# A change to a kernel

A Trainium2 kernel in Tile. Each change is traced through the code before it is run; then its result is given, and at the end why.

## The inputs

From the reference program:

~~~python
D_MODEL = 1024
BATCH = 1
SEQ = 128
DEPTH = 1
DEC_BATCH = 1
DEC_SEQ = 512
PAST_LEN = 128
GRID_W = 64
N_FOURIER_GROUPS = 4
FOURIER_GROUP_W = 128
D_FOURIER = N_FOURIER_GROUPS * FOURIER_GROUP_W
N_HEADS = 4
DK_HEAD = 128
DV_HEAD = 256
DK_TOT = N_HEADS * DK_HEAD
DV_TOT = N_HEADS * DV_HEAD
GATE_RANK = 16
GATE_TEMP = 16.0
CHUNK = 32
D_FF = 2816
N_MOD = 9
RMS_EPS = 1e-6
POS_BASE = 10000.0
IN_COLS = D_FOURIER + 2 * DK_TOT + 2 * DV_TOT + 2 * GATE_RANK + 2 * D_MODEL
kernel_name = "hybrid_fnet_gla_macaron_dit_step"
_drawn_inputs = setup_inputs
def setup_inputs(seed: int = 0) -> dict:
    key = jax.random.key(seed)
    ks = jax.random.split(key, 32)
    L, D = DEPTH, D_MODEL
    def nrm(k, shape, scale):
        return jax.random.normal(k, shape, jnp.float32) * scale
    def gain(k, shape):
        return 1.0 + 0.02 * jax.random.normal(k, shape, jnp.float32)
    st_shape = (DEC_BATCH, L, N_HEADS, DK_HEAD, DV_HEAD)
    return {
        "x_prompt": nrm(ks[0], (BATCH, SEQ, D), 1.0),
        "x_sample": nrm(ks[1], (DEC_BATCH, DEC_SEQ, D), 1.0),
        "state_gla_fwd": nrm(ks[2], st_shape, 1.0),
        "state_gla_bwd": nrm(ks[3], st_shape, 1.0),
        "c": nrm(ks[4], (DEC_BATCH, D), 1.0),
        "c_ctx": nrm(ks[5], (D,), 1.0),
        "w_ada": nrm(ks[6], (L, D, N_MOD * D), D ** -0.5),
        "b_ada": nrm(ks[7], (L, N_MOD * D), 0.02),
        "norm_ffn1": gain(ks[8], (L, D)),
        "w_ffn1_gate": nrm(ks[9], (L, D, D_FF), D ** -0.5),
        "w_ffn1_up": nrm(ks[10], (L, D, D_FF), D ** -0.5),
        "w_ffn1_down": nrm(ks[11], (L, D_FF, D), D_FF ** -0.5),
        "norm_mix": gain(ks[12], (L, D)),
        "w_in": nrm(ks[13], (L, D, IN_COLS), D ** -0.5),
        "w_alpha_fwd": nrm(ks[14], (L, GATE_RANK, DK_TOT), GATE_RANK ** -0.5),
        "b_alpha_fwd": nrm(ks[15], (L, DK_TOT), 0.1),
        "w_alpha_bwd": nrm(ks[16], (L, GATE_RANK, DK_TOT), GATE_RANK ** -0.5),
        "b_alpha_bwd": nrm(ks[17], (L, DK_TOT), 0.1),
        "gla_norm": gain(ks[18], (L, DV_TOT)),
        "w_proj_fourier": nrm(ks[19], (L, D_FOURIER, D), D_FOURIER ** -0.5),
        "w_proj_gla": nrm(ks[20], (L, DV_TOT, D), DV_TOT ** -0.5),
        "w_out": nrm(ks[21], (L, D, D), D ** -0.5),
        "norm_ffn2": gain(ks[22], (L, D)),
        "w_ffn2_gate": nrm(ks[23], (L, D, D_FF), D ** -0.5),
        "w_ffn2_up": nrm(ks[24], (L, D, D_FF), D ** -0.5),
        "w_ffn2_down": nrm(ks[25], (L, D_FF, D), D_FF ** -0.5),
        "final_norm": gain(ks[26], (D,)),
    }
def setup_inputs(seed=0):
    import zlib
    import numpy as np
    out = dict(_drawn_inputs(seed))
    spreads = {}
    factors = {'state_gla_fwd': 58.955,
     'state_gla_bwd': 49.054,
     'norm_ffn1': 6.811,
     'norm_mix': 3.625,
     'gla_norm': 34.552,
     'norm_ffn2': 20.63,
     'final_norm': 7.837,
     'b_alpha_bwd': 2.691}
    for name, (base, spread) in spreads.items():
        noise = np.random.default_rng([zlib.crc32(name.encode()), seed]).standard_normal(out[name].shape)
        drawn = base * np.exp(spread * noise) if base else spread * noise
        out[name] = __import__('jax').numpy.asarray(drawn.astype(out[name].dtype))
    for name, factor in factors.items():
        out[name] = (out[name] * factor).astype(out[name].dtype)
    return out
~~~

## The kernel

This version passes the check below. Parts that the changes do not touch are left out, as marked.

~~~python
from contextlib import ExitStack, nullcontext
import concourse.bass as bass
import concourse.tile as tile
from concourse import mybir
from concourse._compat import with_exitstack
F32 = mybir.dt.float32
F32R = mybir.dt.float32r
U32 = mybir.dt.uint32
AF = mybir.ActivationFunctionType
ALU = mybir.AluOpType
P = 128
D = 1024
KD = 8
NL = 512
NC = 128
N = NL + NC
NH = N // 2
TT = N // P
DFF = 2816
H = 4
DV = 256
EPS = 1e-6
C_F, C_Q, C_K, C_V, C_R, C_A, C_G = 0, 512, 1024, 1536, 2560, 3584, 3616
NPAGES = 26
NBLK = 10
M1, M2 = 2, 4
PARTS = (4, 6, 6, 6)
@with_exitstack
def trunk_kernel(ctx: ExitStack, tc: tile.TileContext, I, O):
    nc = tc.nc
    V, S, G, T, SP = nc.vector, nc.scalar, nc.gpsimd, nc.tensor, nc.sync
    const = ctx.enter_context(tc.tile_pool(name="const", bufs=1))
    pgs = ctx.enter_context(tc.tile_pool(name="pgs", bufs=NPAGES))
    wraw = ctx.enter_context(tc.tile_pool(name="wraw", bufs=2))
    wspl = ctx.enter_context(tc.tile_pool(name="wspl", bufs=NBLK))
    small = ctx.enter_context(tc.tile_pool(name="small", bufs=2))
    pssm = ctx.enter_context(tc.tile_pool(name="pssm", bufs=2, space=bass.MemoryType.PSUM))
    banks = ctx.enter_context(ExitStack())
    ppool = {}
    def psum(wide):
        banks.close()
        ppool.clear()
        uid[0] += 1
        for name, n in (("mm", 2), ("sc", 1)) if wide else (("pb", 6),):
            ppool[name] = banks.enter_context(tc.tile_pool(name=f"{name}{uid[0]}", bufs=n, space=bass.MemoryType.PSUM))
    dpool = ctx.enter_context(tc.tile_pool(name="dpool", bufs=1, space=bass.MemoryType.DRAM))
    uid = [0]
    psum(True)
    def pin(start):
        last = {}
        for i in nc.cur_bb.bb.instructions[start:]:
            prev = last.get(i.engine)
            if prev is not None:
                tc.add_manual_dep(i, prev, mybir.DependencyInfo(mybir.DependencyClass.NoSync,
                                                                mybir.DependencyReason.DATA), reason="pin")
            last[i.engine] = i.name
    def mark():
        return len(nc.cur_bb.bb.instructions)
    def page(dt=F32):
        uid[0] += 1
        return pgs.tile([P, 2, N], dt, tag="pg", name=f"pg{uid[0]}")
    def mm_ps():
        uid[0] += 1
        return ppool["mm"].tile([P, 2, 512], F32, tag="mm", name=f"mm{uid[0]}")
    def sc_ps():
        uid[0] += 1
        return ppool["sc"].tile([P, 2, 512], F32, tag="sc", name=f"sc{uid[0]}")
    def pb_ps():
        uid[0] += 1
        return ppool["pb"].tile([P, 512], F32, tag="pb", name=f"pb{uid[0]}")
    def out_ps():
        return [pb_ps(), pb_ps()] if "pb" in ppool else mm_ps()
    def bank(ps, hf):
        return ps[hf] if isinstance(ps, list) else ps[:, hf, :]
    def sm_ps():
        uid[0] += 1
        return pssm.tile([P, 512], F32, tag="sm", name=f"sm{uid[0]}")
    def sm_tile(shape, tag, dt=F32):
        uid[0] += 1
        return small.tile(shape, dt, tag=tag, name=f"{tag}{uid[0]}")
    def load(w, r0, nk, c0, cols):
        uid[0] += 1
        raw = wraw.tile([P, 2048], F32, tag="wraw", name=f"wraw{uid[0]}")
        v = raw[:, 0:nk * cols].rearrange("p (k c) -> p k c", k=nk)
        SP.dma_start(out=v, in_=w[r0:r0 + nk * P, c0:c0 + cols].rearrange("(k p) c -> p k c", p=P))
        return v
    def split(hi, lo, src, eng=V):
        S.activation(out=hi, in_=src, func=AF.Copy)
        eng.tensor_tensor(out=lo, in0=src, in1=hi.bitcast(F32), op=ALU.subtract)
    def block():
        uid[0] += 1
        return wspl.tile([P, 2, 512], F32R, tag="wspl", name=f"wspl{uid[0]}")
    def wsplit(src, new=block, room=512):
        nk, cols = src.shape[1], src.shape[2]
        per = room // cols
        his, los = [], []
        for k in range(0, nk, per):
            n = min(per, nk - k)
            t = new()
            hi = t[:, 0, 0:n * cols].rearrange("p (k c) -> p k c", k=n)
            lo = t[:, 1, 0:n * cols].rearrange("p (k c) -> p k c", k=n)
            split(hi, lo, src[:, k:k + n, :])
            his += [hi[:, i, :] for i in range(n)]
            los += [lo[:, i, :] for i in range(n)]
        return his, los
    def gemm_part(ps, w, acts, k, hf, nk):
        for ti, (a, b) in enumerate(((0, 0), (0, 1), (1, 0))):
            T.matmul(out=bank(ps, hf)[:, 0:NH], lhsT=w[a][k], rhs=acts[k][:, b, hf * NH:(hf + 1) * NH],
                     start=(k == 0 and ti == 0), stop=(k == nk - 1 and ti == 2))
    def gemm_w(ps, w, acts, hfs=(0, 1)):
        nk = len(acts)
        for k in range(nk):
            for ti, (a, b) in enumerate(((0, 0), (0, 1), (1, 0))):
                for hf in hfs:
                    T.matmul(out=bank(ps, hf)[:, 0:NH], lhsT=w[a][k], rhs=acts[k][:, b, hf * NH:(hf + 1) * NH],
                             start=(k == 0 and ti == 0), stop=(k == nk - 1 and ti == 2))
    def gemm_group(pss, ws, acts, hfs, hooks):
        nk = KD
        for k in range(nk):
            for ps, w in zip(pss, ws):
                for h in hfs:
                    gemm_part(ps, w, acts, k, h, nk)
            if k in hooks:
                hooks[k]()
    def ps_flat(ps):
        return ps[:, :, 0:NH]
    def halves(ap):
        return ap.rearrange("p (h n) -> p h n", h=2)
    def mm3(out, lhs, rhs, start=True, stop=True):
        T.matmul(out=out, lhsT=lhs[0], rhs=rhs[0], start=start, stop=False)
        T.matmul(out=out, lhsT=lhs[0], rhs=rhs[1], start=False, stop=False)
        T.matmul(out=out, lhsT=lhs[1], rhs=rhs[0], start=False, stop=stop)
    ident = const.tile([P, P + 1], F32, name="ident")
    SP.dma_start(out=ident, in_=I["k_id"])
# ... lines 135 to 147 left out
    vecT = const.tile([P, 128], F32, name="vecT")
    V.tensor_copy(vecT[:, 0:r], ps[:, 0:r])
    cs = const.tile([P, KD, 32], F32, name="cs")
# ... lines 151 to 153 left out
    negh = const.tile([P, 8], F32, name="negh")
    V.memset(negh, -0.5)
    eps = const.tile([P, 1], F32, name="eps")
    V.memset(eps, EPS)
    mod = const.tile([P, 9, KD, 2], F32, name="mod")
    def ada_load(i, t0=0, nt=KD):
        cols = nt * P
        kp = D // cols
        out = []
        for k0 in range(0, KD, kp):
            raw = page().rearrange("p a n -> p (a n)")[:, 0:D].rearrange("p (k c) -> p k c", k=kp)
            SP.dma_start(out=raw, in_=I["w_ada"][k0 * P:(k0 + kp) * P, i * D + t0 * P:i * D + t0 * P + cols]
                         .rearrange("(k p) c -> p k c", p=P))
            out += [raw[:, k, :] for k in range(kp)]
        return out
    def ada(i, raws, t0=0, nt=KD):
        ada_post(ada_mm(raws, nt), i, t0, nt)
    def ada_mm(raws, nt):
        ps = sm_ps()
        for k in range(KD):
            ada_step(ps, k, raws[k], nt)
        return ps
    def ada_step(ps, k, raw, nt):
        wv = raw.rearrange("p (t j c) -> p j t c", j=4, c=32)
        for j in range(4):
            T.matmul(out=ps[32 * j:32 * j + 32, 0:nt * 32].rearrange("p (t c) -> p t c", c=32),
                     lhsT=cs[:, k, :], rhs=wv[:, j], start=(k == 0), stop=(k == KD - 1), tile_position=(0, 32 * j))
    def ada_post(ps, i, t0, nt):
        tmp = sm_tile([P, KD * 32], "junk")
        V.transpose(out=tmp[:, 0:nt * 32], in_=ps[:, 0:nt * 32])
        c0 = vr["b_ada"] + i * KD + t0
        V.tensor_tensor(out=mod[:, i, t0:t0 + nt, :], in0=tmp[:, 0:nt * 32].rearrange("p (t c) -> p t c", c=32)[:, :, 0:2],
                        in1=vecT[:, c0:c0 + nt].unsqueeze(2).broadcast_to([P, nt, 2]), op=ALU.add)
    gsc = {}
    def make_gsc(stage, norm, t0=0, nt=KD):
        if stage not in gsc:
            gsc[stage] = const.tile([P, KD, 2], F32, name=f"gsc{stage}")
        c0 = vr[norm] + t0
        g = vecT[:, c0:c0 + nt].unsqueeze(2).broadcast_to([P, nt, 2])
        V.scalar_tensor_tensor(out=gsc[stage][:, t0:t0 + nt], in0=mod[:, 3 * stage + 1, t0:t0 + nt], scalar=1.0, in1=g,
                               op0=ALU.add, op1=ALU.mult)
# ... lines 195 to 199 left out
    X = [xpg[k // 2][:, k % 2, :] for k in range(KD)]
# ... lines 201 to 207 left out
    def tok_turn(t):
        ps = mm_ps().rearrange("p a (k n) -> p (a k) n", n=P)
        for k in range(KD):
            T.transpose(out=ps[:, k, :], in_=xin[t][:, k * P:(k + 1) * P], identity=ident)
        return ps
# ... lines 213 to 229 left out
    def tok_fold(t):
        sq = xin[t].rearrange("p (k n) -> p k n", k=KD)
        if t == 4:
            V.tensor_tensor(out=sq[:, 0:4], in0=sq[:, 0:4], in1=sq[:, 4:8], op=ALU.add)
        V.tensor_tensor(out=sq[:, 0:2], in0=sq[:, 0:2], in1=sq[:, 2:4], op=ALU.add)
        V.tensor_tensor(out=sq[:, 0], in0=sq[:, 0], in1=sq[:, 1], op=ALU.add)
    def tok_stats(ts):
        n = len(ts)
        ps = sm_ps()
        for i, t in enumerate(ts):
            sq = xin[t].rearrange("p (k n) -> p k n", k=KD)
            T.matmul(out=ps[:, i:i + 1], lhsT=sq[:, 0, :], rhs=ones1, start=True, stop=True)
        ms = sm_tile([P, 8], "ms")
        S.activation(out=ms[:, 0:n], in_=ps[:, 0:n], func=AF.Identity, scale=1.0 / D, bias=eps)
        rs = sm_tile([P, 8], "rs")
        G.tensor_tensor(out=rs[:, 0:n], in0=ms[:, 0:n], in1=negh[:, 0:n], op=ALU.pow)
        return rs
    def tok_widen(rs, n):
        rb = sm_tile([P, N], "g")[:, 0:n * P].rearrange("p (t c) -> p t c", t=n)
        V.tensor_copy(rb, rs[:, 0:n].unsqueeze(2).broadcast_to([P, n, P]))
        return rb
    def tok_spread(rb, n, dst):
        ps = sm_ps()
        for i in range(n):
            T.matmul(out=ps[:, i * P:(i + 1) * P], lhsT=rb[:, i, :], rhs=ident, start=True, stop=True)
        S.activation(out=dst, in_=ps[:, 0:n * P], func=AF.Copy)
    GB = 64
    NG = NH // GB
    HSEG = (((0, 0, NH),), ((0, NH, NL), (1, NL, N)))
    class Norm:
        def __init__(self, stage, full=False):
            self.stage, self.F = stage, [] if full else None
            self.acc = page()
            self.hs = []
            self.rs = [None, None]
        def add(self, X, k, hf):
            a, b = hf * NH, (hf + 1) * NH
            if k == 0:
                S.activation(out=self.acc[:, 0, a:b], in_=X[k][:, a:b], func=AF.Square)
            else:
                sq = sm_tile([P, NH], "sqh")
                S.activation(out=sq, in_=X[k][:, a:b], func=AF.Square)
                V.tensor_tensor(out=self.acc[:, 0, a:b], in0=self.acc[:, 0, a:b], in1=sq, op=ALU.add)
        def stats(self, hf):
            a = hf * NH
            ps = sm_ps()
            for g in range(NG):
                T.matmul(out=ps[0:GB, g:g + 1], lhsT=self.acc[:, 0, a + g * GB:a + (g + 1) * GB], rhs=ones1,
                         start=True, stop=True)
            ms = sm_tile([P, 8], "ms")
            V.tensor_scalar(out=ms[0:GB, 0:NG], in0=ps[0:GB, 0:NG], scalar1=1.0 / D, scalar2=EPS,
                            op0=ALU.mult, op1=ALU.add)
            self.rs[hf] = sm_tile([P, 8], "rs")
            G.tensor_tensor(out=self.rs[hf][0:GB, 0:NG], in0=ms[0:GB, 0:NG], in1=negh[0:GB, 0:NG], op=ALU.pow)
        def spread(self, hf):
            rb = sm_tile([P, N], "t")[0:GB, 0:NG * P].rearrange("p (g c) -> p g c", g=NG)
            V.tensor_copy(rb, self.rs[hf][0:GB, 0:NG].unsqueeze(2).broadcast_to([GB, NG, P]))
            self.R = sm_ps()
            for g in range(NG):
                T.matmul(out=self.R[:, g * GB:(g + 1) * GB], lhsT=rb[:, g, :], rhs=ident[0:GB, 0:GB], start=True, stop=True)
        def apply(self, X, hf, ks=range(KD)):
            g, sh = gsc[self.stage], mod[:, 3 * self.stage]
            for k in ks:
                if len(self.hs) <= k:
                    self.hs.append(page(F32R))
                    if self.F is not None and k < KD // 2:
                        self.F.append(page())
                h = self.hs[k]
                t = sm_tile([P, NH], "hn")
                for r, a, b in HSEG[hf]:
                    o = a - hf * NH
                    V.scalar_tensor_tensor(out=t[:, o:o + b - a], in0=X[k][:, a:b], scalar=g[:, k, r:r + 1],
                                           in1=self.R[:, o:o + b - a], op0=ALU.mult, op1=ALU.mult)
                    S.activation(out=h[:, 0, a:b], in_=t[:, o:o + b - a], func=AF.Identity, bias=sh[:, k, r:r + 1])
                if self.F is not None:
                    f = self.F[k % (KD // 2)][:, k // (KD // 2), :]
                    for r, a, b in HSEG[hf]:
                        o = a - hf * NH
                        S.activation(out=f[:, a:b], in_=t[:, o:o + b - a], func=AF.Identity, bias=sh[:, k, r:r + 1])
                for r, a, b in HSEG[hf]:
                    o = a - hf * NH
                    V.scalar_tensor_tensor(out=h[:, 1, a:b], in0=t[:, o:o + b - a], scalar=sh[:, k, r:r + 1],
                                           in1=h[:, 0, a:b].bitcast(F32), op0=ALU.add, op1=ALU.subtract)
    def add_gated(ps, gate, X, k, hf):
        for r, a, b in HSEG[hf]:
            o = a - hf * NH
            V.scalar_tensor_tensor(out=X[k][:, a:b], in0=bank(ps, hf)[:, o:o + b - a], scalar=gate[:, k, r:r + 1],
                                   in1=X[k][:, a:b], op0=ALU.mult, op1=ALU.add)
    def halved(wd, r0, acts, gate, X, each, mid, cut=NH):
        nk = len(acts)
        late = []
        def flush():
            while late:
                late.pop(0)()
        for hf, c0, c1 in ((0, 0, cut), (1, cut, N)):
            for mp in range(4):
                rd = load(wd, r0, nk, mp * 256, 256)
                for m in range(2):
                    k = 2 * mp + m
                    w = wsplit(rd[:, :, m * P:(m + 1) * P])
                    ps = pb_ps() if "pb" in ppool else mm_ps()[:, hf, :]
                    for i in range(nk):
                        for ti, (a, b) in enumerate(((0, 0), (0, 1), (1, 0))):
                            T.matmul(out=ps[:, 0:c1 - c0], lhsT=w[a][i], rhs=acts[i][:, b, c0:c1],
                                     start=(i == 0 and ti == 0), stop=(i == nk - 1 and ti == 2))
                    flush()
                    for r, a, b in ((0, c0, min(c1, NL)), (1, NL, c1)):
                        if a < b:
                            V.scalar_tensor_tensor(out=X[k][:, a:b], in0=ps[:, a - c0:b - c0], scalar=gate[:, k, r:r + 1],
                                                   in1=X[k][:, a:b], op0=ALU.mult, op1=ALU.add)
                    late.append(lambda k=k, hf=hf: each(k, hf))
                    if hf == 1 and k in mid:
                        late.append(mid[k])
        flush()
    def even(h):
        return h[:, :, 0:NH]
    def odd(h):
        return h[:, :, NH:N]
    class Act7:
        def __init__(self, hs, F):
            n = len(hs) // 2
            pt = [page(F32R) for _ in range(n)]
            p4 = [page(F32R) for _ in range((n + 1) // 2)]
            self.b11 = [even(h) for h in hs[:n]]
            self.b21 = [even(h) for h in hs[n:]]
            self.b22 = [odd(h) for h in hs[n:]]
            self.t1 = [odd(h) for h in hs[:n]]
            self.t2 = [even(p) for p in pt]
            self.t3 = [odd(p) for p in pt]
            self.t4 = [(even, odd)[k % 2](p4[k // 2]) for k in range(n)]
            self.n = n
            self.f = [[F[k + i * n][:, c:c + NH] for i in range(2) for c in (0, NH)] for k in range(n)]
        def each(self, step):
            for k in range(self.n):
                step(k)
        def sum13(self, k, eng=G):
            f11, f12, f21, f22 = self.f[k]
            G.tensor_tensor(out=f11, in0=f12, in1=f11, op=ALU.subtract)
            eng.tensor_tensor(out=f12, in0=f22, in1=f12, op=ALU.subtract)
        def sum2(self, k):
            f11, f12, f21, f22 = self.f[k]
            V.tensor_tensor(out=f22, in0=f22, in1=f11, op=ALU.subtract)
        def sum4(self, k, eng=G):
            f11, f12, f21, f22 = self.f[k]
            eng.tensor_tensor(out=f21, in0=f21, in1=f22, op=ALU.subtract)
        def put1(self, k, eng=V):
            split(self.t1[k][:, 0, :], self.t1[k][:, 1, :], self.f[k][0], eng)
        def put2(self, k, eng=V):
            split(self.t2[k][:, 0, :], self.t2[k][:, 1, :], self.f[k][3], eng)
        def put3(self, k, eng=V):
            split(self.t3[k][:, 0, :], self.t3[k][:, 1, :], self.f[k][1], eng)
        def put4(self, k, eng=V):
            split(self.t4[k][:, 0, :], self.t4[k][:, 1, :], self.f[k][2], eng)
    def paired(pages):
        return [p[:, i, :] for i in range(2) for p in pages]
    class Pair7:
        def __init__(self, raw, act, take):
            n = self.n = raw.shape[1] // 2
            self.a11, self.a12, self.a21, self.a22 = [raw[:, k:k + n, c:c + P] for c in (0, P) for k in (0, n)]
            self.act, self.take = act, take
            self.w, self.p, self.s = {}, {}, set()
        def block(self):
            n = self.n
            return block()[:, :, 0:n * P].rearrange("p s (k c) -> p s k c", k=n)
        def sum(self, i):
            if i in self.s:
                return
            self.s.add(i)
            if i == 7:
                self.weights(1)
                G.tensor_tensor(out=self.a11, in0=self.a11, in1=self.a21, op=ALU.subtract)
            if i == 5:
                self.sum(7)
                G.tensor_tensor(out=self.a21, in0=self.a21, in1=self.a22, op=ALU.add)
            if i == 6:
                self.sum(5)
                self.weights(4)
                G.tensor_tensor(out=self.a22, in0=self.a22, in1=self.a11, op=ALU.subtract)
            if i == 3:
                self.sum(6)
                self.weights(2)
                G.tensor_tensor(out=self.a12, in0=self.a12, in1=self.a22, op=ALU.subtract)
        def weights(self, i):
            if i in self.w:
                return
            self.sum(i)
            self.w[i] = self.block()
            src = {1: self.a11, 2: self.a12, 3: self.a12, 4: self.a22, 5: self.a21, 6: self.a22, 7: self.a11}[i]
            split(self.w[i][:, 0], self.w[i][:, 1], src)
        def product(self, i):
            self.weights(i)
            a = self.act
            x = {1: a.b11, 2: a.b21, 3: a.b22, 4: a.t4, 5: a.t1, 6: a.t2, 7: a.t3}[i]
            self.p[i] = pb_ps()[:, 0:NH]
            for k in range(self.n):
                for ti, (s, t) in enumerate(((0, 0), (0, 1), (1, 0))):
                    T.matmul(out=self.p[i], lhsT=self.w[i][:, s, k, :], rhs=x[k][:, t, :], start=(k == 0 and ti == 0),
                             stop=(k == self.n - 1 and ti == 2))
        def begin(self):
            self.product(1)
            self.product(2)
            self.take.c11(self.p[1], self.p[2])
        def end(self):
            self.product(7)
            self.product(4)
            self.product(6)
            self.take.uv(self.p[6], self.p[7])
            self.take.c21(self.p[4])
            self.product(5)
            self.take.c22(self.p[5])
            self.product(3)
            self.take.c12(self.p[3])
        def run(self):
            self.begin()
            self.end()
    class Take:
        def c11(self, p1, p2):
            self.x0, self.x1 = self.out()
            self.u, self.v = [sm_tile([P, NH], t) for t in ("hn", "sqh")]
            S.activation(out=self.u, in_=p1, func=AF.Copy)
            V.tensor_tensor(out=self.x0[:, 0:NH], in0=self.u, in1=p2, op=ALU.add)
        def uv(self, p6, p7):
            V.tensor_tensor(out=self.u, in0=self.u, in1=p6, op=ALU.add)
            self.mixed = V.tensor_tensor(out=self.v, in0=self.u, in1=p7, op=ALU.add)
        def c21(self, p4):
            V.tensor_tensor(out=self.x1[:, 0:NH], in0=self.v, in1=p4, op=ALU.add)
        def c22(self, p5):
            V.tensor_tensor(out=self.x1[:, NH:N], in0=self.v, in1=p5, op=ALU.add)
            V.tensor_tensor(out=self.u, in0=self.u, in1=p5, op=ALU.add)
            self.done(1)
        def c12(self, p3):
            self.last = V.tensor_tensor(out=self.x0[:, NH:N], in0=self.u, in1=p3, op=ALU.add)
            self.done(0)
        def out(self):
            return [sm_tile([P, N], self.tag) for _ in range(2)]
    class TakeGate(Take):
        tag = "g"
        def done(self, i):
            x = self.x1 if i else self.x0
            S.activation(out=x, in_=x, func=AF.Silu)
    class TakeUp(Take):
        tag = "t"
        def __init__(self, gate, hid):
            self.g, self.hid, self.h = gate, hid, [None, None]
        def done(self, i):
            x, g = (self.x1, self.g.x1) if i else (self.x0, self.g.x0)
            G.tensor_tensor(out=x, in0=x, in1=g, op=ALU.mult)
            self.h[i] = page(F32R)
            split(self.h[i][:, 0, :], self.h[i][:, 1, :], x)
            if i == 0:
                self.hid += self.h
    def ffn(hs, F, wg, wu, wd, gate, X, entry, each, mid, parts, fill=lambda: None, first=None, cut=NH):
        def swiglu(pg, pu):
            g = sm_tile([P, N], "g")
            t = sm_tile([P, N], "t")
            for hf in range(2):
                c = slice(hf * NH, (hf + 1) * NH)
                S.activation(out=g[:, c], in_=bank(pg, hf)[:, 0:NH], func=AF.Silu)
                V.tensor_tensor(out=t[:, c], in0=bank(pu, hf)[:, 0:NH], in1=g[:, c], op=ALU.mult)
            return t
        def keep(t, hid):
            h = page(F32R)
            split(h[:, 0, :], h[:, 1, :], t)
            hid.append(h)
        f0 = 0
        late = []
        def down(f0, nf, hid, take):
            per = KD // nf * 2
            for m in range(KD):
                if m % per == 0:
                    rd = load(wd, f0 * P, nf, m * P, per * P)
                with tc.issue_after((take.mixed if m < M2 else take.last).ins) if m >= M1 else nullcontext():
                    w = wsplit(rd[:, :, m % per * P:(m % per + 1) * P])
                pd = out_ps()
                gemm_w(pd, w, hid)
                for hf in range(2):
                    add_gated(pd, gate, X, m, hf)
        for nf in parts:
            hid = []
            for f in range(f0, f0 + nf, 2):
                if f == 0:
                    w = first
                    if w is None:
                        rg = load(wg, 0, KD, 0, 256)
                        ru = load(wu, 0, KD, 0, 256)
                        w = [wsplit(raw[:, :, i * P:(i + 1) * P]) for i in range(2) for raw in (rg, ru)]
                    p = [out_ps() for _ in range(3)]
                    entry(p, w)
                    m1 = mark()
                    act = Act7(hs, paired(F))
                    tg = TakeGate()
                    pair = Pair7(load(wg, 0, KD, 2 * P, 256), act, tg)
                    act.each(act.sum13)
                    t = swiglu(p[0], p[1])
                    pair.weights(1)
                    pair.weights(2)
                    act.each(act.put3)
                    keep(t, hid)
                    pu = out_ps()
                    gemm_w(pu, w[3], hs)
                    act.each(act.sum2)
                    pair.sum(5)
                    act.each(act.sum4)
                    pair.weights(7)
                    act.each(act.put4)
                    pair.weights(4)
                    t = swiglu(p[2], pu)
                    act.each(act.put2)
                    pair.begin()
                    pair.weights(6)
                    keep(t, hid)
                    act.each(act.put1)
                    pair.weights(5)
                    pin(m1)
                    fill()
                else:
                    if pair:
                        pair.end()
                        pair = None
                    else:
                        tg = TakeGate()
                        Pair7(load(wg, 0, KD, f * P, 256), act, tg).run()
                    fill()
                    if late:
                        late.pop()(tg)
                    Pair7(load(wu, 0, KD, f * P, 256), act, TakeUp(tg, hid)).run()
                    fill()
            if f0 + nf == DFF // P:
                halved(wd, f0 * P, hid, gate, X, each, mid, cut)
                break
            late.append(lambda take, f0=f0, nf=nf, hid=hid: down(f0, nf, hid, take))
            f0 += nf
    Rsb = page()
    LAG = (3, 1)
    chunks = ((0, 2), (2, 2), (4, 4))
    raws = [[ada_load(i, *chunks[0]) for i in (1, 0)]]
    strips = [load(I[w], 0, KD, 0, 256) for w in ("w_ffn1_gate", "w_ffn1_up")]
    raws += [[ada_load(i, *ch) for i in (1, 0)] for ch in chunks[1:]]
    hs1, F1 = [], []
    def chunk_mod(ci):
        ada(1, raws[ci][0], *chunks[ci])
        make_gsc(0, "norm_ffn1", *chunks[ci])
        ada(0, raws[ci][1], *chunks[ci])
    def chunk_apply(ks):
        for k in ks:
            h = page(F32R)
            t = sm_tile([P, N], "t")
            for r, a, b in ((0, 0, NL), (1, NL, N)):
                sh = mod[:, 0, k, r:r + 1]
                V.scalar_tensor_tensor(out=t[:, a:b], in0=X[k][:, a:b], scalar=gsc[0][:, k, r:r + 1], in1=Rsb[:, 0, a:b],
                                       op0=ALU.mult, op1=ALU.mult)
                S.activation(out=h[:, 0, a:b], in_=t[:, a:b], func=AF.Identity, bias=sh)
            if k < KD // 2:
                F1.append(page())
            f = F1[k % (KD // 2)][:, k // (KD // 2), :]
            for r, a, b in ((0, 0, NL), (1, NL, N)):
                S.activation(out=f[:, a:b], in_=t[:, a:b], func=AF.Identity, bias=mod[:, 0, k, r:r + 1])
            for r, a, b in ((0, 0, NL), (1, NL, N)):
                V.scalar_tensor_tensor(out=h[:, 1, a:b], in0=t[:, a:b], scalar=mod[:, 0, k, r:r + 1],
                                       in1=h[:, 0, a:b].bitcast(F32), op0=ALU.add, op1=ALU.subtract)
            hs1.append(h)
    m0 = mark()
    turned = [tok_turn(0)]
    first = [None] * 4
    def strip_split(i):
        f, m = ((0, 0), (1, 0), (0, 1), (1, 1))[i]
        first[i] = wsplit(strips[f][:, :, m * P:(m + 1) * P])
    m0 = mark()
    for t in range(TT):
        if t + 1 < TT:
            turned.append(tok_turn(t + 1))
        tok_load(t, turned[t])
        if t >= 1:
# ... lines 603 to 605 left out
    for j in range(4):
        S.activation(out=xpg[j][:, :, NL:N], in_=turned[4][:, 2 * j:2 * j + 2, :], func=AF.Copy)
    ada_post(aps[0], 1, *chunks[0])
    aps.append(ada_mm(raws[0][1], 2))
    tok_fold(4)
    rsB = tok_stats((3, 4))
# ... lines 612 to 622 left out
    strip_split(3)
    psum(False)
    def group1(p, _):
        def a(ci, i):
            ada(i, raws[ci][1 - i], *chunks[ci])
            if i == 1:
                make_gsc(0, "norm_ffn1", *chunks[ci])
            else:
                chunk_apply(range(chunks[ci][0], sum(chunks[ci])))
        def g(k):
            for ps, w in zip(p, first):
                for hf in range(2):
                    gemm_part(ps, w, hs1, k, hf, KD)
# ... lines 636 to 642 left out
    hg = [const.tile([P, KD, 2], F32, name=f"hg{i}") for i in range(2)]
    def half_gate(t, i):
        V.tensor_scalar(out=t, in0=mod[:, i], scalar1=0.5, scalar2=None, op0=ALU.mult)
    def ada_stream(order):
        for i in order:
            ps = sm_ps()
            for k in range(KD):
                raw = page().rearrange("p a n -> p (a n)")[:, 0:D]
                SP.dma_start(out=raw, in_=I["w_ada"][k * P:(k + 1) * P, i * D:(i + 1) * D])
                ada_step(ps, k, raw, KD)
                if k == KD - 1:
                    ada_post(ps, i, 0, KD)
# ... lines 655 to 665 left out
    def ada_fill():
        for _ in range(quota.pop(0) if quota else 0):
            next(stream, None)
    nm2 = Norm(1)
    def norm_hooks(nm, X, hf, k1, k2):
        def f1():
            nm.stats(hf)
        def f2():
            nm.spread(hf)
            nm.apply(X, hf)
        return {k1: f1, k2: f2}
# ... lines 677 to 697 left out
        V.tensor_tensor(out=wal[b - 16:b, :], in0=walr[b - 16:b, :], in1=wal[b - 16:b, :].bitcast(F32), op=ALU.subtract)
    def tok_weights(c0, n, new=block, room=512):
        his, los = [], []
        for k0 in (0, 4):
            h, l = wsplit(load(w_in, k0 * P, 4, c0, n), new, room)
            his += h
            los += l
        return his, los
    def tok_gemm(ps_out, w, t):
        for k in range(KD):
            for ti, (a, b) in enumerate(((0, 0), (0, 1), (1, 0))):
                T.matmul(out=ps_out, lhsT=h2[k][:, a, t * P:(t + 1) * P], rhs=w[b][k],
                         start=(k == 0 and ti == 0), stop=(k == KD - 1 and ti == 2))
    def tok_page():
        return page().rearrange("p a n -> p (a n)").rearrange("p (t c) -> p t c", t=TT)
    def gate_r(dst, src, hd):
        S.activation(out=dst, in_=src, func=AF.Silu)
        g = glan[:, hd * DV:(hd + 1) * DV].unsqueeze(1).broadcast_to([P, dst.shape[1], DV])
        V.tensor_tensor(out=dst, in0=dst, in1=g, op=ALU.mult)
    def proj_tok(w, n, each, ts):
        per = 512 // n
# ... lines 719 to 730 left out
    def qk_weights(hd):
        return [wsplit(load(w_in, 0, KD, c0 + hd * P, P)) for c0 in (C_Q, C_K)]
    def qk_out(pss):
        qk = page()
        for i, ps in enumerate(pss):
            S.activation(out=halves(qk[:, i, :]), in_=ps_flat(ps), func=AF.Copy, scale=QS if i == 0 else 1.0)
        return qk
    def proj_qk(hd):
        pss = []
        for w in qk_weights(hd):
            pss.append(mm_ps())
            gemm_w(pss[-1], w, h2)
        return qk_out(pss)
    def proj_v(hd):
        vt = tok_page()
        proj_tok(tok_weights(C_V + hd * DV, DV), DV,
                 lambda t, m, ps: V.tensor_copy(vt[:, t:t + m, :], ps), range(TT))
        return vt
    def proj_r(hd):
        gt = tok_page()
        proj_tok(tok_weights(C_R + hd * DV, DV), DV, lambda t, m, ps: gate_r(gt[:, t:t + m, :], ps, hd), range(TT))
        return gt
    QS = 2.0 * float(P) ** -0.5
    HL = H - 1
# ... lines 755 to 758 left out
    def r_alr(t, m, ps):
        src = ps[:, :, DV:DV + 32].rearrange("p t (d c) -> p t d c", d=2)
        dst = [alr_d[:, t:t + m, :, 16 * i:16 * i + 16] for i in range(3)]
        S.activation(out=dst[0].bitcast(F32R), in_=src, func=AF.Copy)
        V.tensor_tensor(out=dst[1].bitcast(F32R), in0=src, in1=dst[0], op=ALU.subtract)
        V.tensor_copy(dst[2], dst[0])
        gate_r(g_last[:, t:t + m, :], ps[:, :, 0:DV], HL)
# ... lines 766 to 769 left out
    xd = dpool.tile([P, KD, N], F32, name="xd")
# ... lines 771 to 783 left out
    od = dpool.tile([P, KD, N], F32, name="od")
    def head(hd, qk, before):
        q2, kk = qk[:, 0, :], qk[:, 1, :]
        tot = page()
        t1 = page()
        t2 = page()
# ... lines 790 to 803 left out
        V.tensor_tensor(out=t1, in0=t1, in1=t2, op=ALU.subtract)
        S.activation(out=tot, in_=t1, func=AF.Exp, scale=1.0 / 16.0)
        R = page()
        L = page()
        V.scalar_tensor_tensor(out=R[:, 0, :], in0=q2, scalar=0.5, in1=tot[:, 0, :], op0=ALU.mult, op1=ALU.mult)
        V.scalar_tensor_tensor(out=L[:, 1, :], in0=q2, scalar=0.5, in1=tot[:, 1, :], op0=ALU.mult, op1=ALU.mult)
# ... lines 810 to 812 left out
        PT = pt2[:, 0, :]
# ... lines 814 to 819 left out
        V.tensor_tensor(out=PTc, in0=scf.rearrange("p (c i) -> p c i", c=TT),
                        in1=eye.unsqueeze(1).broadcast_to([P, TT, P]), op=ALU.mult)
# ... lines 822 to 826 left out
        def side(ap, h, i):
            return ap.rearrange("p (b s i) -> p b s i", s=2, i=h)[:, :, i, :]
# ... lines 829 to 857 left out
        for dr, src, cs_ in ((0, L[:, 0, :], (0, 1, 2, 4)), (1, R[:, 1, :], (1, 2, 3, 4))):
# ... lines 859 to 890 left out
        V.tensor_scalar(out=ms[:, 0:TT], in0=ssq[:, 0:TT], scalar1=1.0 / DV, scalar2=EPS, op0=ALU.mult, op1=ALU.add)
        rs = sm_tile([P, 8], "rs")
        G.tensor_tensor(out=rs[:, 0:TT], in0=ms[:, 0:TT], in1=negh[:, 0:TT], op=ALU.pow)
# ... lines 894 to 896 left out
        def turn():
            for e in range(2):
                o = sm_tile([P, N], "t")
                ps = out_ps()
                for c in range(TT):
                    T.transpose(out=bank(ps, c // 4)[:, c % 4 * P:(c % 4 + 1) * P], in_=op[:, c, e * P:(e + 1) * P],
                                identity=ident)
                for i, (a, b) in enumerate(((0, NL), (NL, N))):
                    S.activation(out=o[:, a:b], in_=bank(ps, i)[:, 0:b - a], func=AF.Copy)
                SP.dma_start(out=od[:, 2 * hd + e, :], in_=o)
# ... lines 907 to 913 left out
    gbd = [dpool.tile([P, KD, N], F32, name=f"gbd{i}") for i in range(2)]
    def plain(raw, acts, done):
        for m in range(2):
            w = wsplit(raw[:, :, m * P:(m + 1) * P])
            ps = out_ps()
            gemm_w(ps, w, acts)
            done(m, ps)
    class TakeBranch(Take):
        tag = "g"
        def __init__(self, i, mp):
            self.i, self.mp = i, mp
        def done(self, m):
            g = self.x1 if m else self.x0
            S.activation(out=g, in_=g, func=AF.Sigmoid)
            SP.dma_start(out=gbd[self.i][:, 2 * self.mp + m, :], in_=g)
# ... lines 929 to 936 left out
    raw = load(w_in, 0, KD, C_G + D, 256)
# ... lines 938 to 941 left out
    def first_gate(m):
        g = sm_tile([P, N], "g")
        for hf in range(2):
            S.activation(out=g[:, hf * NH:(hf + 1) * NH], in_=bank(ps[m], hf)[:, 0:NH], func=AF.Sigmoid)
        SP.dma_start(out=gbd[1][:, m, :], in_=g)
# ... lines 947 to 967 left out
    for mp in range(2, 4):
# ... lines 969 to 971 left out
        raw = page()
# ... lines 973 to 978 left out
    class TakeF(Take):
        def out(self):
            self.fp = page()
            return [self.fp[:, i, :] for i in range(2)]
        def done(self, m):
            pass
    fs = []
# ... lines 986 to 990 left out
    for mp in range(4):
# ... lines 992 to 995 left out
        V.tensor_tensor(out=fe[:, 1:256], in0=f[:, 1:256], in1=f[:, 511:256:-1], op=ALU.add)
        V.memset(fo[:, 0:1], 0.0)
        V.tensor_tensor(out=fo[:, 1:256], in0=f[:, 1:256], in1=f[:, 511:256:-1], op=ALU.subtract)
# ... lines 999 to 1035 left out
    def load_ga(k):
        g = sm_tile([P, N], "t")
        SP.dma_start(out=g, in_=gbd[0][:, k, :])
        return g
# ... lines 1040 to 1050 left out
    for mp in range(4):
        def proj(m, ps):
            k = 2 * mp + m
            g = ga.pop(k) if k in ga else load_ga(k)
            for hf in range(2):
                c = slice(hf * NH, (hf + 1) * NH)
                V.tensor_tensor(out=ya[k][:, c], in0=bank(ps, hf)[:, 0:NH], in1=g[:, c], op=ALU.mult)
        plain(load(I["w_proj_fourier"], 0, 4, mp * 256, 256), mT, proj)
        if mp == 0:
            act.each(act.sum2)
            act.each(act.sum4)
        act.each(getattr(act, f"put{(3, 4, 2, 1)[mp]}"))
    yin = [None] * KD
    class TakeY(Take):
        tag = "t"
        def __init__(self, mp):
            self.k = 2 * mp
        def out(self):
            self.g = []
            for i in range(2):
                self.g.append(sm_tile([P, N], "g"))
                SP.dma_start(out=self.g[i], in_=gbd[1][:, self.k + i, :])
                yin[self.k + i] = page(F32R)
            return Take.out(self)
        def half(self, i, hf):
            c = slice(hf * NH, (hf + 1) * NH)
            x, y = (self.x0, self.x1)[i][:, c], yin[self.k + i]
            V.tensor_tensor(out=x, in0=x, in1=self.g[i][:, c], op=ALU.mult)
            V.tensor_tensor(out=x, in0=x, in1=ya[self.k + i][:, c], op=ALU.add)
            split(y[:, 0, c], y[:, 1, c], x)
        def done(self, i):
            self.half(i, 0)
            self.half(i, 1)
    for mp in range(4):
        Pair7(load(I["w_proj_gla"], 0, KD, mp * 256, 256), act, TakeY(mp)).run()
    xpg = [page() for _ in range(4)]
    X = [xpg[k // 2][:, k % 2, :] for k in range(KD)]
    for j in range(4):
        SP.dma_start(out=xpg[j], in_=xd[:, 2 * j:2 * j + 2, :])
    nm3 = Norm(2, True)
    halved(I["w_out"], 0, yin, mod[:, 5], X, lambda k, hf: nm3.add(X, k, hf), norm_hooks(nm3, X, 0, 0, 1))
    fng = page().rearrange("p a n -> p (a n)")[:, 0:D]
# ... lines 1093 to 1096 left out
    for hf, g in enumerate(groups):
        Y.append([page().rearrange("p a n -> p (a n)")[:, 0:D] for _ in g])
        fss.append(const.tile([P, len(g), KD], F32, name=f"fss{hf}"))
    def each2(k, hf):
        ps = [pb_ps(), pb_ps()]
        for i, t in enumerate(groups[hf]):
            T.transpose(out=ps[i % 2][:, i // 2 * P:(i // 2 + 1) * P], in_=X[k][:, t * P:(t + 1) * P], identity=ident)
        for i, t in enumerate(groups[hf]):
            src = ps[i % 2][:, i // 2 * P:(i // 2 + 1) * P]
            junk = sm_tile([P, KD * 32], "junk")
            S.activation(out=junk[:, 0:P], in_=src, func=AF.Square, accum_out=fss[hf][:, i, k:k + 1])
        for i, t in reversed(list(enumerate(groups[hf]))):
            src = ps[i % 2][:, i // 2 * P:(i // 2 + 1) * P]
            V.tensor_tensor(out=Y[hf][i][:, k * P:(k + 1) * P], in0=src, in1=fng[:, k * P:(k + 1) * P], op=ALU.mult)
    def after3(hf):
        n = len(groups[hf])
        ms = sm_tile([P, 8], "ms")
        V.tensor_reduce(out=ms[:, 0:n], in_=fss[hf], op=ALU.add, axis=mybir.AxisListType.X)
        V.tensor_scalar(out=ms[:, 0:n], in0=ms[:, 0:n], scalar1=1.0 / D, scalar2=EPS, op0=ALU.mult, op1=ALU.add)
        rs = sm_tile([P, 8], "rs")
        G.tensor_tensor(out=rs[:, 0:n], in0=ms[:, 0:n], in1=negh[:, 0:n], op=ALU.pow)
        for i, t in enumerate(groups[hf]):
            y = Y[hf][i]
            V.tensor_scalar(out=y[:, 0:640], in0=y[:, 0:640], scalar1=rs[:, i:i + 1], scalar2=None, op0=ALU.mult)
            S.activation(out=y[:, 640:D], in_=y[:, 640:D], func=AF.Copy, scale=rs[:, i:i + 1])
            SP.dma_start(out=O[1][0, t * P:(t + 1) * P, :] if t < 4 else O[0][0, :, :], in_=y)
    def group2(p, w):
        gemm_group(p, w[0:3], nm3.hs, (0,), norm_hooks(nm3, X, 1, 2, 5))
        gemm_group(p, w[0:3], nm3.hs, (1,), {})
    ffn(nm3.hs, nm3.F, I["w_ffn2_gate"], I["w_ffn2_up"], I["w_ffn2_down"], hg[1], X,
        group2, each2, {2: lambda: after3(0)}, PARTS, cut=cut)
    after3(1)
_INS = ["x_prompt", "x_sample", "state_gla_fwd", "state_gla_bwd", "c", "c_ctx", "w_ada", "b_ada", "norm_ffn1",
# ... lines 1130 to 1132 left out
_LAYERED = {"w_ada", "w_ffn1_gate", "w_ffn1_up", "w_ffn1_down", "w_in", "w_alpha_fwd", "w_alpha_bwd",
            "w_proj_fourier", "w_proj_gla", "w_out", "w_ffn2_gate", "w_ffn2_up", "w_ffn2_down"}
_VECS = ["c", "c_ctx", "b_ada", "norm_ffn1", "norm_mix", "norm_ffn2", "b_alpha_fwd", "b_alpha_bwd"]
_OUTS = [((1, 128, 1024), "float32"), ((1, 512, 1024), "float32"),
         ((1, 1, 4, 128, 256), "float32"), ((1, 1, 4, 128, 256), "float32")]
def _shape_constants():
    import numpy as np
    j = np.arange(P)[:, None]
    i = np.arange(P)[None, :]
    kid = np.zeros((P, P + 1), np.float32)
    kid[:, 0:P] = np.eye(P)
    kid[:, P] = 1.0
    msk = np.zeros((P, 8, P), np.float32)
    msk[:, 0] = np.eye(P)
    for l in range(7):
        h = 1 << l
        msk[:, l + 1] = (i // (2 * h) == j // (2 * h)) & (i // h != j // h)
    nf = D // 4
    omega = (np.float32(10000.0) ** (-np.arange(nf, dtype=np.float32) / np.float32(nf))).astype(np.float32)
    ra = np.arange(8, dtype=np.float32)[None, :] * omega[:, None]
    ca = np.arange(64, dtype=np.float32)[None, :] * omega[:, None]
    prow = np.concatenate([np.sin(ra), np.cos(ra)], 0).astype(np.float32).reshape(4, P, 8).transpose(1, 0, 2)
    pcol = np.concatenate([np.sin(ca), np.cos(ca)], 0).astype(np.float32).reshape(4, P, 64).transpose(1, 0, 2)
    pos = np.concatenate([prow.reshape(P, -1), pcol.reshape(P, -1)], 1)
    t = np.arange(256)[:, None]
    u = np.arange(512)[None, :]
    ang = 2.0 * np.pi * ((t * u) % 512) / 512.0
    cos = np.cos(ang) / np.sqrt(512.0)
    sin = -np.sin(ang) / np.sqrt(512.0)
    sin[0] = (1.0 - 2.0 * (np.arange(512) % 2)) / np.sqrt(512.0)
    dft = np.concatenate([cos, sin], 0).astype(np.float32)
    a = 2.0 * np.pi * ((i * j) % P) / P
    chn = np.concatenate([np.cos(a), np.sin(a), np.cos(a), -np.sin(a)], 0) / np.sqrt(128.0)
    dft = np.ascontiguousarray(np.concatenate([dft, chn.astype(np.float32)], 1))
    return {"k_id": kid, "k_msk": msk, "k_pos": np.ascontiguousarray(pos), "k_dft": dft}
def kernel(**inputs):
    import numpy as _np
    import concourse.bacc as _bacc
    import concourse.tile as _tile
    from concourse import mybir as _mybir
    from concourse.bass_utils import run_bass_kernel_spmd as _run
    nc = _bacc.Bacc("TRN2", target_bir_lowering=False, num_devices=1)
    arrays, ins, outs = {}, {}, []
    host = {}
    for name in _INS:
        a = _np.asarray(inputs[name])
        host[name] = _np.ascontiguousarray(a[0] if name in _LAYERED else a)
    host["k_vecs"] = _np.concatenate([host.pop(n).reshape(-1, P) for n in _VECS])
    host.update(_shape_constants())
    for name, a in host.items():
        arrays[f"in_{name}_dram"] = a
        ins[name] = nc.dram_tensor(f"in_{name}_dram", a.shape, _mybir.dt.from_np(a.dtype), kind="ExternalInput").ap()
    for i, (shape, dtype) in enumerate(_OUTS):
        dt = _mybir.dt.from_np(_np.dtype(dtype))
        outs.append(nc.dram_tensor(f"out_{i}_dram", shape, dt, kind="ExternalOutput").ap())
    with _tile.TileContext(nc) as tc:
        trunk_kernel(tc, ins, outs)
    r = _run(nc, [arrays], core_ids=[0])
    return tuple(r.results[0][f"out_{i}_dram"] for i in range(len(_OUTS)))
~~~

## The check

Each version is built for the chip and then run in the instruction-level simulator with its race detector on. The run must end, and the outputs must be finite and agree with the reference within bounds. A version can fail by a data race, a semaphore race, a deadlock, NaN or inf, wrong values, a read of memory that it has not written, or a refusal by the build. The simulator fills memory that was never written with NaN and refuses most reads of bytes that still belong to an earlier tile. Tile gives a tile its slot at its first write; tiles of one tag take their slots in the order in which the code first writes them, while other ready work may be reordered; a deadlock over slots is found when the kernel is built. The race detector takes semaphore waits and drains, with what follows from them, as order. Queue order serves between TensorE's matmuls and transposes, except in the row-tile case below; on another engine it does not order a compute instruction's write after an earlier compute instruction's read, whatever the distance. It also counts as data races, when nothing orders them, two engines on one PSUM bank and 32-partition quadrant, reads included; two matmuls from different row tiles of one tiling mode into one bank and quadrant; and two Pool instructions in which different Q7 cores both read or both write the same 16 partitions, the cores being counted from each operand's start partition. A wait on an engine's compute instruction covers its earlier compute instructions. Most reads of SBUF or PSUM bytes last written under another tensor's name are refused, padding included.

## Change 1, to the kernel above

~~~diff
--- before.py
+++ after.py
@@ -21,10 +21,10 @@
 DV = 256
 EPS = 1e-6
 C_F, C_Q, C_K, C_V, C_R, C_A, C_G = 0, 512, 1024, 1536, 2560, 3584, 3616
-NPAGES = 26
+NPAGES = 29
 NBLK = 10
 M1, M2 = 2, 4
-PARTS = (4, 6, 6, 6)
+PARTS = (6, 6, 6, 4)
 @with_exitstack
 def trunk_kernel(ctx: ExitStack, tc: tile.TileContext, I, O):
     nc = tc.nc
@@ -383,9 +383,10 @@
     def paired(pages):
         return [p[:, i, :] for i in range(2) for p in pages]
     class Pair7:
-        def __init__(self, raw, act, take):
+        def __init__(self, raw, act, take, alternate=False):
             n = self.n = raw.shape[1] // 2
-            self.a11, self.a12, self.a21, self.a22 = [raw[:, k:k + n, c:c + P] for c in (0, P) for k in (0, n)]
+            ks = (slice(0, 2 * n, 2), slice(1, 2 * n, 2)) if alternate else (slice(0, n), slice(n, 2 * n))
+            self.a11, self.a12, self.a21, self.a22 = [raw[:, k, c:c + P] for c in (0, P) for k in ks]
             self.act, self.take = act, take
             self.w, self.p, self.s = {}, {}, set()
         def block(self):
@@ -467,17 +468,63 @@
         def done(self, i):
             x = self.x1 if i else self.x0
             S.activation(out=x, in_=x, func=AF.Silu)
+    class Hidden7:
+        def __init__(self):
+            self.b11, self.b21, self.b22, self.t1, self.t2, self.t3, self.t4 = [[] for _ in range(7)]
+            self.p4 = None
+        def put(self, where, dst, src):
+            split(dst[:, 0, :], dst[:, 1, :], src)
+            where.append(dst)
+        def second(self, x1):
+            self.h1 = page(F32R)
+            self.put(self.b21, even(self.h1), x1[:, 0:NH])
+            self.put(self.b22, odd(self.h1), x1[:, NH:N])
+        def first(self, x0, x1):
+            h0, pt = page(F32R), page(F32R)
+            f11, f12, f21, f22 = x0[:, 0:NH], x0[:, NH:N], x1[:, 0:NH], x1[:, NH:N]
+            self.put(self.b11, even(h0), f11)
+            G.tensor_tensor(out=f11, in0=f12, in1=f11, op=ALU.subtract)
+            G.tensor_tensor(out=f12, in0=f22, in1=f12, op=ALU.subtract)
+            self.put(self.t1, odd(h0), f11)
+            G.tensor_tensor(out=f22, in0=f22, in1=f11, op=ALU.subtract)
+            self.put(self.t3, odd(pt), f12)
+            G.tensor_tensor(out=f21, in0=f21, in1=f22, op=ALU.subtract)
+            self.put(self.t2, even(pt), f22)
+            if self.p4 is None:
+                self.p4 = page(F32R)
+                self.put(self.t4, even(self.p4), f21)
+            else:
+                self.put(self.t4, odd(self.p4), f21)
+                self.p4 = None
+    class HiddenPlain(list):
+        def one(self, x):
+            h = page(F32R)
+            split(h[:, 0, :], h[:, 1, :], x)
+            return h
+        def second(self, x1):
+            self.h1 = self.one(x1)
+        def first(self, x0, x1):
+            self += [self.one(x0), self.h1]
     class TakeUp(Take):
         tag = "t"
         def __init__(self, gate, hid):
-            self.g, self.hid, self.h = gate, hid, [None, None]
+            self.g, self.hid = gate, hid
         def done(self, i):
             x, g = (self.x1, self.g.x1) if i else (self.x0, self.g.x0)
             G.tensor_tensor(out=x, in0=x, in1=g, op=ALU.mult)
-            self.h[i] = page(F32R)
-            split(self.h[i][:, 0, :], self.h[i][:, 1, :], x)
-            if i == 0:
-                self.hid += self.h
+            if i:
+                self.hid.second(x)
+            else:
+                self.hid.first(x, self.x1)
+    class TakeDown(Take):
+        tag = "t"
+        def __init__(self, mp, gate, X):
+            self.mp, self.gate, self.X = mp, gate, X
+        def done(self, i):
+            k, x = 2 * self.mp + i, self.x1 if i else self.x0
+            for r, a, b in ((0, 0, NL), (1, NL, N)):
+                V.scalar_tensor_tensor(out=self.X[k][:, a:b], in0=x[:, a:b], scalar=self.gate[:, k, r:r + 1],
+                                       in1=self.X[k][:, a:b], op0=ALU.mult, op1=ALU.add)
     def ffn(hs, F, wg, wu, wd, gate, X, entry, each, mid, parts, fill=lambda: None, first=None, cut=NH):
         def swiglu(pg, pu):
             g = sm_tile([P, N], "g")
@@ -487,25 +534,13 @@
                 S.activation(out=g[:, c], in_=bank(pg, hf)[:, 0:NH], func=AF.Silu)
                 V.tensor_tensor(out=t[:, c], in0=bank(pu, hf)[:, 0:NH], in1=g[:, c], op=ALU.mult)
             return t
-        def keep(t, hid):
-            h = page(F32R)
-            split(h[:, 0, :], h[:, 1, :], t)
-            hid.append(h)
         f0 = 0
         late = []
         def down(f0, nf, hid, take):
-            per = KD // nf * 2
-            for m in range(KD):
-                if m % per == 0:
-                    rd = load(wd, f0 * P, nf, m * P, per * P)
-                with tc.issue_after((take.mixed if m < M2 else take.last).ins) if m >= M1 else nullcontext():
-                    w = wsplit(rd[:, :, m % per * P:(m % per + 1) * P])
-                pd = out_ps()
-                gemm_w(pd, w, hid)
-                for hf in range(2):
-                    add_gated(pd, gate, X, m, hf)
+            for mp in range(KD // 2):
+                Pair7(load(wd, f0 * P, nf, mp * 256, 256), hid, TakeDown(mp, gate, X), True).run()
         for nf in parts:
-            hid = []
+            hid = HiddenPlain() if f0 + nf == DFF // P else Hidden7()
             for f in range(f0, f0 + nf, 2):
                 if f == 0:
                     w = first
@@ -520,11 +555,10 @@
                     tg = TakeGate()
                     pair = Pair7(load(wg, 0, KD, 2 * P, 256), act, tg)
                     act.each(act.sum13)
-                    t = swiglu(p[0], p[1])
+                    t0 = swiglu(p[0], p[1])
                     pair.weights(1)
                     pair.weights(2)
                     act.each(act.put3)
-                    keep(t, hid)
                     pu = out_ps()
                     gemm_w(pu, w[3], hs)
                     act.each(act.sum2)
@@ -533,12 +567,13 @@
                     pair.weights(7)
                     act.each(act.put4)
                     pair.weights(4)
-                    t = swiglu(p[2], pu)
+                    t1 = swiglu(p[2], pu)
                     act.each(act.put2)
                     pair.begin()
                     pair.weights(6)
-                    keep(t, hid)
+                    hid.second(t1)
                     act.each(act.put1)
+                    hid.first(t0, t1)
                     pair.weights(5)
                     pin(m1)
                     fill()
@@ -1171,7 +1206,7 @@
     import concourse.tile as _tile
     from concourse import mybir as _mybir
     from concourse.bass_utils import run_bass_kernel_spmd as _run
-    nc = _bacc.Bacc("TRN2", target_bir_lowering=False, num_devices=1)
+    nc = _bacc.Bacc("TRN2", target_bir_lowering=False, num_devices=1, dynamic_dma_scratch_size=1024)
     arrays, ins, outs = {}, {}, []
     host = {}
     for name in _INS:
~~~

### Trace

1. The diff, hunk by hunk.
 - `NPAGES` goes from 26 to 29 slots of tag "pg"; `PARTS` goes from (4, 6, 6, 6) to (6, 6, 6, 4).
 - `Pair7` gains `alternate`, which changes the k slices of the raw weight.
 - `Hidden7`, `HiddenPlain` and `TakeDown` are new. They touch tags "pg", "t", "hn" and "sqh", and tag "pb" through `Pair7`.
 - `TakeUp.done` calls `second` and `first` in place of its own page and split.
 - `down` becomes four `Pair7` runs, and `issue_after` goes.
 - In block f == 0, `keep` goes, and `t0` and `t1` live until `hid.second` and `hid.first`.
 - `Bacc` gets `dynamic_dma_scratch_size=1024`.

2. Space. A page is 2 * 640 * 4 = 5120 bytes per partition, so three more take 15360. The Trainium skill's SBUF page puts the DMA descriptor scratch at 16 KiB; 16384 - 1024 = 15360. The two cancel exactly, so the total stays that of the kernel above. The printed DMAs are issued from SP, and the skill says that HWDGE has no SBUF ring. Pool DMAs in left-out lines cannot be judged.

3. Do the alternate slices fit? With nf = 6, n = 3: `raw` is [128, 6, 256], 1536 of 2048 columns. `slice(0, 6, 2)` gives 0, 2, 4 and `slice(1, 6, 2)` gives 1, 3, 5. The block uses 3 * 128 = 384 of 512 columns. `a11` is the even-k weight at column 0 and `a12` the odd-k one, which matches hidden pairs where x0 is feature block f and x1 is f + 1. Shapes close.

4. Is the algebra that of `Act7`? There f11 = f12 - f11, f12 = f22 - f12, f22 = f22 - f11, f21 = f21 - f22, and t1, t2, t3, t4 take f11, f22, f12, f21. `first` does the same four subtractions in the same dependency order. `b11` is split before f11 changes, and `second` has split x1 before f21 and f22 change. The list order per pair is k = 0, 1, 2, as in the weights. `Pair7.product` finds b11, b21, b22 and t1 to t4 on the object. Values close.

5. `TakeDown`. The c11, c21, c22 and c12 writes fill x0 and x1 in full before `done(0)`; `done(1)` comes after both halves of x1. The gate and X operands are SBUF tiles, and the ranges (0, 512) and (512, 640) cover all tokens. Each product is one "pb" bank of 320 fp32 columns, 1280 of 2048 bytes. This closes.

6. Tag "t" has two slots. In block f == 0, `t0` takes one and `t1` the other, both held to `hid.first`. Between them stand `pair.begin()` with two "g" tiles plus "hn" and "sqh", and weight splits. No third "t" is asked for inside the pinned range. In `down`, two "t" tiles per mp are released before the next `TakeUp`, and `tg` sits in "g". Its u and v are finished by then. No cycle over small tags.

7. Last part: f0 = 18, nf = 4, 18 + 4 = 22 = DFF // P, so `HiddenPlain` is used. It is a list of [x0 page, h1 page] pairs in feature order, and `halved` indexes it with nk = 4. Closed. `Hidden7` goes only to `down`.

8. How many pages does a part of `Hidden7` hold? Pair 0 makes h1, h0, pt and a new `p4`: 4. Pair 1 makes h1, h0 and pt, takes `odd(self.p4)` and sets `self.p4 = None`: 3. Pair 2 finds `self.p4 is None` and makes h1, h0, pt and p4: 4. Total 11, where the plain form held 6. All stay until `down`, since its products read every list.

9. What else is live at that point in the first FFN? X: 4. `hs`: 8, all read by later gate and up products through b11, b21, b22 and t1. `Act7`: 4 pt pages and 2 p4 pages. F's four pages end with `put1`. The sum is 4 + 8 + 6 + 11 = 29, exactly the slots. Could `fill` pages for the w_ada stream block? They may wait for `down`, but `down` first writes no new page and does not read them, so other ready work passes. The stream is partly left out, but its printed loop gives no cycle.

10. The second FFN. Live: `xpg` 4, `nm3.hs` 8, `Act7` 6, as before. `nm3.acc` ends with `nm3.stats(1)` in `group2`, and `nm3.F` ends with `put1`. One more: `fng = page()...` stands before the `ffn` call, and `each2` reads it with `in1=fng[:, k * P:(k + 1) * P]`. Is it written early? The printed code after the four left-out lines never writes it, neither in `each2`, `after3` nor `group2`, so its write lies in those lines, ahead of `ffn` in code order. Tiles of one tag are first written in that order, so fng has a slot before any hidden page and keeps it until the final `halved`. The Y pages are first written in `each2`, so they do not count here.

11. The slots by hand, first part of the second FFN. Base: 4 + 8 + 6 + 1 = 19. Block f == 0 adds 4: 23, plus the four F pages on their way out, at most 27. Pair f = 2 adds 3: 26. Pair f = 4: h1 27, h0 28, pt 29, then `self.p4 = page(F32R)` asks for the 30th of 29.

12. What could free a slot? X and fng last to the end; `hs` and `Act7` pages are read by the gate and up products of f = 6 and later, including the up product of f = 6 that comes after `down`, and by those to f = 20. The ten hidden pages are read by `down`, whose `product(4)` reads t4[2], which is written into the very page that waits. That is a cycle: t4[2] waits for a slot, the slot waits for `down` (or for later gates and ups), and `down` waits for t4[2]. Later ups need pages of tag "pg" behind it in first-write order, so they cannot run first. Reordering does not help.

13. Check against the version above: its second FFN held 19 + 6 = 25 of 26 with plain hidden pages, and the f == 0 block 19 + 4 + 2 = 25. The count agrees with a passing kernel, so no page is counted that is not there.

14. Forecast. Algebra, slices, PSUM banks and space close. The page pool is one short in the second FFN, on every schedule, because fng takes the slot that makes the first FFN fit exactly. Such a slot cycle is found at build. The remaining doubt is the left-out lines around fng.

Verdict before the run: it deadlocks (chance of passing: 7 in 100).

### Result

The version deadlocked.

~~~text
DeadlockException: Deadlock detected!
Tile pg1844_12853 (needed by I-12854, InstActivation from kernel.py::88) is waiting for a slot of tag 'pg' of pool 'pgs' (bufs=29); all of that tag's slots are held by pg1611_11211, pg1612_11212, pg1613_11213, pg1614_11214, pg1668_11629, pg1671_11636, pg1674_11643, pg1677_11650, pg1680_11657, pg1682_11663, pg1684_11669, pg1686_11675, pg1711_11870, pg1746_12147, pg1747_12148, pg1748_12149, pg1749_12150, pg1750_12151, pg1751_12152, pg1770_12307, pg1771_12320, pg1772_12321, pg1773_12334, pg1798_12530, pg1801_12554, pg1802_12555, pg1839_12815, pg1842_12839, pg1843_12840.
Tile t1870_13017 (needed by I-13080, InstTensorTensor from kernel.py::458) is waiting for a slot of tag 't' of pool 'small' (bufs=2); all of that tag's slots are held by t1828_12737, t1869_13016.
Tile wraw1940_13440 (needed by I-13441, InstDMACopy from kernel.py::85) is waiting for a slot of tag 'wraw' of pool 'wraw' (bufs=2); all of that tag's slots are held by wraw1902_13214, wraw1921_13327.
Tile wspl1917_13293 (needed by I-13294, InstActivation from kernel.py::88) is waiting for a slot of tag 'wspl' of pool 'wspl' (bufs=10); all of that tag's slots are held by wspl1875_13036, wspl1894_13149, wspl1896_13164, wspl1898_13180, wspl1900_13198, wspl1903_13216, wspl1905_13229, wspl1911_13249, wspl1913_13262, wspl1915_13277.
Tile pb1897_13167 (needed by I-13168, InstMatmult from kernel.py::427) is waiting for a slot of tag 'pb' of pool 'pb1212' (bufs=6); all of that tag's slots are held by pb1876_13039, pb1880_13070, pb1882_13088, pb1887_13119, pb1893_13139, pb1895_13152.
If the tiles on a line above must be live at the same time, raise bufs= for their tag or give some of them another tag.
  line 1223, in kernel: with _tile.TileContext(nc) as tc:
~~~

## Trying a fix

Steps 10 to 12 found this. `pg1844` is `self.p4`, the thirtieth page over `bufs=29`; among the holders, `pg1711` fits `fng`, idle until `each2`. This repair empties that slot: save `fng` to DRAM and reload it for the final `halved`.

~~~diff
--- before.py
+++ after.py
@@ -1130,8 +1130,14 @@
     groups = ((0, 1, 2), (3, 4))
     Y, fss = [], []
+    fgd = dpool.tile([P, D], F32, name="fgd")
+    SP.dma_start(out=fgd[:, 0:D], in_=fng)
+    fback = []
     for hf, g in enumerate(groups):
         Y.append([page().rearrange("p a n -> p (a n)")[:, 0:D] for _ in g])
         fss.append(const.tile([P, len(g), KD], F32, name=f"fss{hf}"))
     def each2(k, hf):
+        if not fback:
+            fback.append(page().rearrange("p a n -> p (a n)")[:, 0:D])
+            SP.dma_start(out=fback[0], in_=fgd[:, 0:D])
         ps = [pb_ps(), pb_ps()]
         for i, t in enumerate(groups[hf]):
@@ -1143,5 +1149,5 @@
         for i, t in reversed(list(enumerate(groups[hf]))):
             src = ps[i % 2][:, i // 2 * P:(i // 2 + 1) * P]
-            V.tensor_tensor(out=Y[hf][i][:, k * P:(k + 1) * P], in0=src, in1=fng[:, k * P:(k + 1) * P], op=ALU.mult)
+            V.tensor_tensor(out=Y[hf][i][:, k * P:(k + 1) * P], in0=src, in1=fback[0][:, k * P:(k + 1) * P], op=ALU.mult)
     def after3(hf):
         n = len(groups[hf])
~~~

Without `fng` the second FFN peaks at 4 + 8 + 6 + 11 = 29 pages, as the first does. The reload is first written in the final `halved`, after every `Hidden7` page, where only X, four plain pages and the Y pages compete. SBUF does not grow. The risks are a left-out line that writes `fng` only in part or reads it later, and a further fault, in values or a race, that the deadlock hid. Chance of passing: 80 in 100.

The patched version passed the check.

The pass confirms that moving `fng` out frees the missing slot; the version was not run on a chip. The patch cures the fault, keeps the whole change and gives up a resident `fng` for two DMAs. Where `fng` is written was guessed from left-out lines. Shorter `parts` for the second FFN, untested, might also serve.

## Why change 1 failed

A tile that has a slot keeps it until its last access, read or write, is done, so a wait for a slot is a deadlock when every holder's last access depends, directly or through first-write order, on the tile that waits. Tile gives slots at first write, in code order per tag. Before the change a part held at most six plain hidden pages, so the second FFN stood at 19 + 6 = 25 of 26 even with `fng` resident.

On a chip. The build stops while the instructions are being ordered, so no program exists and nothing reaches a chip.

The trace in hindsight. The forecast was right. Steps 10 to 12 decided it: a base of 19 with `fng`, then 23, 26 and 29, and the 30th page at `self.p4 = page(F32R)`. Step 13 draws one false inference, "so no page is counted that is not there": 25 of 26 in passing code excludes no overcount; the message's list of 29 holders does. The other numbers recount correctly: 15360 bytes, 11 pages per `Hidden7` of three pairs, 29 in the first FFN. Step 10 placed the write of `fng` in left-out lines, and step 9 allowed for the partly left-out stream. The holder `pg1711`, numbered between the `hs` and the `Act7` pages, fits the first, and the pass of the patched version, still with 29 slots, shows that `fng` held the missing slot and that no further slot was missing.

To carry over. When a change makes a stage keep more pages until a later consumer, count every live tile of that tag at each place where the stage runs, including a long-lived page such as `fng` that only one call site has.
